# A change to a kernel

A Trainium2 kernel in raw Bass. Each change is traced through the code before it is run; then its result is given, and at the end why.

## The inputs

From the reference program:

~~~python
D_MODEL = 1024
BATCH = 1
SEQ = 128
DEPTH = 2
DEC_BATCH = 1
DEC_SEQ = 256
PAST_LEN = 128
GRID_W = 64
HEAD_DIM = 64
NA_HEADS = 4
NA_WIDTH = NA_HEADS * HEAD_DIM
NA_WIN_ROWS = 8
NA_WIN_COLS = 16
NA_QBLK_COLS = 16
NA_KBLK_COLS = NA_QBLK_COLS + NA_WIN_COLS
SC_WIDTH = 256
DA_HEADS = 4
DA_DIM = 64
DA_QK_WIDTH = 2 * DA_HEADS * DA_DIM
DA_V_WIDTH = DA_HEADS * 2 * DA_DIM
MIX_WIDTH = NA_WIDTH + SC_WIDTH + DA_V_WIDTH
IN_WIDTH = 3 * NA_WIDTH + 3 * SC_WIDTH + 2 * DA_QK_WIDTH + DA_V_WIDTH
IN_SPLITS = (NA_WIDTH, 2 * NA_WIDTH, 3 * NA_WIDTH,
             3 * NA_WIDTH + SC_WIDTH, 3 * NA_WIDTH + 2 * SC_WIDTH, 3 * NA_WIDTH + 3 * SC_WIDTH,
             3 * NA_WIDTH + 3 * SC_WIDTH + DA_QK_WIDTH, 3 * NA_WIDTH + 3 * SC_WIDTH + 2 * DA_QK_WIDTH)
QBLK = 128
ROPE_BASE = 10000.0
N_EXPERTS = 16
N_EXPERT_GROUPS = 4
EXPERTS_PER_GROUP = N_EXPERTS // N_EXPERT_GROUPS
TOP_K = 2
D_EXPERT = 256
DEEPNORM_ALPHA = (2 * DEPTH) ** 0.25
LN_EPS = 1e-5
def setup_inputs(seed: int = 0) -> dict:
    key = jax.random.key(seed)
    def nrm(i, shape, std):
        return jax.random.normal(jax.random.fold_in(key, i), shape, jnp.float32) * std
    D = D_MODEL
    return {
        "x_prompt": nrm(0, (BATCH, SEQ, D), 1.0),
        "x_sample": nrm(1, (DEC_BATCH, DEC_SEQ, D), 1.0),
        "cache_na_k": nrm(2, (DEC_BATCH, DEPTH, PAST_LEN, NA_HEADS, HEAD_DIM), 1.0),
        "cache_na_v": nrm(3, (DEC_BATCH, DEPTH, PAST_LEN, NA_HEADS, HEAD_DIM), 1.0),
        "cache_da_k": nrm(4, (DEC_BATCH, DEPTH, PAST_LEN, 2 * DA_HEADS, DA_DIM), 1.0),
        "cache_da_v": nrm(5, (DEC_BATCH, DEPTH, PAST_LEN, DA_HEADS, 2 * DA_DIM), 1.0),
        "c": nrm(6, (DEC_BATCH, D), 1.0),
        "c_ctx": nrm(7, (D,), 1.0),
        "w_mod": nrm(8, (DEPTH, D, 6 * D), 0.5 * D ** -0.5),
        "b_mod": nrm(9, (DEPTH, 6 * D), 0.02),
        "w_in": nrm(10, (DEPTH, D, IN_WIDTH), D ** -0.5),
        "na_rel_bias": nrm(11, (DEPTH, NA_HEADS, 2 * NA_WIN_ROWS - 1, 2 * NA_WIN_COLS - 1), 0.1),
        "sc_conv_w": nrm(12, (DEPTH, 3, SC_WIDTH), 3 ** -0.5),
        "sc_conv_b": nrm(13, (DEPTH, SC_WIDTH), 0.02),
        "da_lambda": nrm(14, (DEPTH, 4, DA_DIM), 0.1),
        "da_norm_g": 1.0 + nrm(15, (DEPTH, 2 * DA_DIM), 0.02),
        "w_out": nrm(16, (DEPTH, MIX_WIDTH, D), DEEPNORM_BETA * MIX_WIDTH ** -0.5),
        "ln1_g": 1.0 + nrm(17, (DEPTH, D), 0.02),
        "ln1_b": nrm(18, (DEPTH, D), 0.02),
        "w_router": nrm(19, (D, N_EXPERTS), D ** -0.5),
        "b_router": nrm(20, (N_EXPERTS,), 0.01),
        "moe_w1": nrm(21, (DEPTH, N_EXPERTS, D, D_EXPERT), D ** -0.5),
        "moe_w3": nrm(22, (DEPTH, N_EXPERTS, D, D_EXPERT), D ** -0.5),
        "moe_w2": nrm(23, (DEPTH, N_EXPERTS, D_EXPERT, D), DEEPNORM_BETA * D_EXPERT ** -0.5),
        "ln2_g": 1.0 + nrm(24, (DEPTH, D), 0.02),
        "ln2_b": nrm(25, (DEPTH, D), 0.02),
    }
def setup_inputs(seed=0):
    import zlib
    import numpy as np
    out = dict(_drawn_inputs(seed))
    spreads = {}
    factors = {'cache_na_k': 7.546,
     'cache_na_v': 6.631,
     'na_rel_bias': 64.0,
     'sc_conv_b': 30.94,
     'da_lambda': 4.216,
     'da_norm_g': 28.77,
     'b_router': 2.704}
    for name, (base, spread) in spreads.items():
        noise = np.random.default_rng([zlib.crc32(name.encode()), seed]).standard_normal(out[name].shape)
        drawn = base * np.exp(spread * noise) if base else spread * noise
        out[name] = __import__('jax').numpy.asarray(drawn.astype(out[name].dtype))
    for name, factor in factors.items():
        out[name] = (out[name] * factor).astype(out[name].dtype)
    return out
~~~

## The kernel

This version passes the check below. Parts that the changes do not touch are left out, as marked.

~~~python
from contextlib import ExitStack
import numpy as np
import concourse.bass as bass
from concourse import mybir
ALU = mybir.AluOpType
ACT = mybir.ActivationFunctionType
AX = mybir.AxisListType
F32 = mybir.dt.float32
BF16 = mybir.dt.bfloat16
U32 = mybir.dt.uint32
P = 128
D = 1024
KC = D // P
DEPTH = 2
TILES = 3
T = TILES * P
LAT = 2 * P
GRID_W = 64
DA_HEADS = 4
# ... lines 20 to 23 left out
DE = 256
# ... lines 25 to 35 left out
RING = 8
ITEM = 2048
N_MOD = 6
W_IN0, MODS0, W_OUT0, NEXT0, ITEMS = 0, 12, 28, 32, 40
T_FIRST, T_ACTIVE, T_COUNT, T_LAST, T_NONE, T_CODE, T_STOP, T_WHO = 0, 1, 2, 3, 4, 5, 21, 22
N_TAB = T_WHO + E
COLS = BLOCKS + 1
# ... lines 43 to 46 left out
VALUES = 3
KEY0 = VALUES * TILES
ROPES = 8
# ... lines 50 to 54 left out
(C_ID, C_SWAP, C_COS, C_SIN, C_MASK, C_LT4, C_NUM, C_TOK, C_PREV, C_ROWS, C_HALF, C_UTRI, C_IOTA) = (
    0, 128, 256, 512, 768, 832, 848, 880, 892, 1148, 1168, 1176, 1304)
N_KEPT = 1176
N_CONST = 1432
SLOT_BANK = {"A": 0, "B": 2, "C": 4, "D": 6, "E": 7}
STEPS = [("da", h, t) for h in range(DA_HEADS) for t in range(TILES)] + \
        [("na", h, t) for h in range(NA_HEADS) for t in range(TILES)]
N_STEPS = len(STEPS)
MIX_DELAY = 4
def projection_order():
    order = []
    for n in range(KEY0):
        if n == 0:
            order.append(("hT", 0))
        order.append(("proj", n))
        if n % VALUES == 0 and n // VALUES < TILES - 1:
            order.append(("xn", n // VALUES + 1))
        if n % VALUES == 1 and n // VALUES < TILES - 1:
# ... lines 73 to 80 stand in the diff
            order.append(("kout",))
    return order
def projected(n):
    return (n % VALUES, n // VALUES) if n < KEY0 else (VALUES + (n - KEY0) // 2, (n - KEY0) % 2)
def psum_plan():
    jobs, at = [], 0
# ... lines 87 to 94 stand in the diff
        if i + 2 < N_STEPS:
            jobs.append((("score", i + 2), "ABC"[(i + 2) % 3]))
        jobs.append((("probT", i), "D"))
        if i > 0:
            last, g, u = STEPS[i - 1]
            if u == 0:
                jobs.append((("out", last, g), "E"))
            if last == "da" and u == 2:
                jobs.append((("mod", 2 + g), "D"))
        if mixes < DA_HEADS and i == 3 * mixes + 2 + MIX_DELAY:
            jobs.append((("mixT", mixes), "D"))
            mixes += 1
    jobs += [(("y", t), "ABC"[t]) for t in range(TILES)]
    for t in range(TILES):
        jobs += [(("h2T", t), "ABC"[t]), (("logit", t), "E")]
    jobs.append(("place", "E"))
    jobs.append(("index", "D"))
    turn, plan = {s: 0 for s in SLOT_BANK}, {}
    for name, slot in jobs:
        assert name not in plan, name
        plan[name] = (slot, turn[slot])
        turn[slot] += 1
    return plan, turn
def hybrid_step_kernel(nc, walls, experts_in, x_in, cond_in, cache_in, bias_in, conv_in, lam_in, lamc_in, gain_in,
                       ln_in, router_in, brouter_in, bmod_in, bmod1_in, const_in,
                       y_prompt, y_sample, new_na_k, new_na_v, new_da_k, new_da_v):
    plan, turns = psum_plan()
# ... lines 122 to 124 left out
    with ExitStack() as ctx:
# ... lines 126 to 146 left out
        wide = sb("wide", [P, 1280])
# ... lines 148 to 150 left out
        const = sb("const", [P, N_KEPT])
# ... lines 152 to 165 left out
        on = head[:, T:2 * T].rearrange("p (t d) -> p t d", t=TILES)
        mrow1 = head[:, 0:512].rearrange("p (v n) -> p v n", v=2)
        sq = wide[:, 768:1152].rearrange("p (t d) -> p t d", t=TILES)
# ... lines 169 to 178 left out
        pair = wide[:, 0:1024].rearrange("p (b n) -> p b n", b=2)
        sel = v_sb[:, :, :].rearrange("p a b -> p (a b)").bitcast(BF16)[:, 0:2 * TILES * P]\
            .rearrange("p (c s) -> p c s", c=2 * TILES)
        where = sb("where", [P, 2 * TILES, 2, COLS], BF16)
# ... lines 183 to 187 left out
        tab = sb("tab", [P, N_TAB])
        tabu = sb("tabu", [P, N_TAB], U32)
        from_block = sb("from_block", [P, 2], U32)
# ... lines 191 to 197 stand in the diff
        xn = act_a
        h2 = shared[:, 0:3072].rearrange("p (t d) -> p t d", t=TILES)
        mix = tail[:, 0:TILES * D].rearrange("p (c t) -> p c t", c=8)
        hT = act_b.rearrange("p (k t) -> p k t", k=KC)
        kT = shared[:, 0:3072].rearrange("p (c t) -> p c t", c=6)
        qT = shared[:, 3072:7680].rearrange("p (c t) -> p c t", c=12)
# ... lines 204 to 213 left out
        ring_free = sem("ring_free")
        full = {s: sem(f"full_{s}") for s in SLOT_BANK}
# ... lines 216 to 225 left out
        pre_half, pre_full, pre_root, pre_rooted = (sem(f"pre_{n}") for n in ("half", "full", "root", "rooted"))
# ... lines 227 to 229 left out
        mod1_full, mod1_rows, mod1T_full, mod1_biased, mod1_ready = (
            sem(n) for n in ("mod1_full", "mod1_rows", "mod1T_full", "mod1_biased", "mod1_ready"))
        gate1_in, mod2_in, gate2_in = sem("gate1_in"), sem("mod2_in"), sem("gate2_in")
        roped = sem("roped")
        kout_ready, state_out = sem("kout_ready"), sem("state_out")
        bias_ready = sem("bias_ready")
        max_ready, prob_ready, av_done = sem("max_ready"), sem("prob_ready"), sem("av_done")
        ms_ready, rms_ready, on_ready, mix_sc = sem("ms_ready"), sem("rms_ready"), sem("on_ready"), sem("mix_sc")
        y_half = sem("y_half")
# ... lines 239 to 257 left out
        def bank(name, n=1):
            b = SLOT_BANK[plan[name][0]]
            return psum[:, b:b + n, :] if n > 1 else psum[:, b, :]
        def claim(eng, L, name):
            slot, turn = plan[name]
            eng.wait_ge(free[slot], L * turns[slot] + turn + 1)
        def produced(ins, name):
            ins.then_inc(full[plan[name][0]], 1)
        def await_product(eng, L, name):
            slot, turn = plan[name]
            eng.wait_ge(full[slot], L * turns[slot] + turn + 1)
        def read_out(ins, name):
            ins.then_inc(free[plan[name][0]], 1)
# ... lines 271 to 276 stand in the diff
            at = [0]
            def restart():
                at[0] = 0
                eng.sem_clear(done)
            def link(ins):
                at[0] += 1
                ins.then_inc(done, 1)
                eng.wait_ge(done, at[0])
            return restart, link
        ps_mod1 = psum[:, 6, :].rearrange("p (v n) -> p v n", v=2)
# ... lines 287 to 292 left out
        def stop_here(eng, name):
            eng.sem_inc(passed[name], 1)
        block = ctx.enter_context(nc.Block())
        @block.sync
        def _(sp):
# ... lines 298 to 302 left out
            sp.dma_start(const[:, :], const_in[:, 0:N_KEPT]).then_inc(const_in_s, 16)
            for t in (1, 2):
                sp.dma_start(x[:, t, :], x_in[t]).then_inc(x_in_s[t], 16)
            sp.dma_start(wide[:, 0:2 * P], const_in[:, N_KEPT:N_CONST]).then_inc(router_in_s, 16)
            sp.dma_start(routw[:, :, :], router_in).then_inc(router_in_s, 16)
            sp.dma_start(broute[:, :], brouter_in.partition_broadcast(P)).then_inc(router_in_s, 16)
            with sp.Fori(0, DEPTH) as L:
# ... lines 310 to 315 left out
                def fill(L, turn):
                    for s in range(RING):
                        sp.wait_ge(ring_free, L * ITEMS + turn * RING + (s + 1))
# ... lines 319 to 350 left out
                for r in range(2, E):
# ... lines 352 to 364 left out
                    with sp.Else():
                        if r >= BUFS:
                            sp.wait_ge(down_full, used)
                        sp.sem_inc(up_in[q], 16)
                        sp.sem_inc(down_in[q], 16)
        @block.tensor
        def _(pe):
# ... lines 372 to 399 stand in the diff
                    for c in range(2):
                        ins = pe.transpose(ps_mod1T[:, v, c, :], mrow1[:, v, c * P:(c + 1) * P], ident)
                ins.then_inc(mod1T_full, 1)
# ... lines 403 to 405 left out
            def project(L, n, w):
                name = ("proj", n)
                piece, part = projected(n)
                if piece not in w:
                    w[piece] = item(L, W_IN0 + piece).rearrange("p (k n) -> p k n", k=KC)
                if n < KEY0 and n % VALUES == 0:
                    await_read(pe, L, ("hT", part))
                claim(pe, L, name)
                for k in range(KC):
                    if n < KEY0:
                        ins = pe.matmul(bank(name)[:, 0:256], hT[:, k, part * P:(part + 1) * P], w[piece][:, k, :],
                                        start=(k == 0), stop=(k == KC - 1))
# ... lines 418 to 434 stand in the diff
                if i == 0:
                    pe.wait_ge(roped, L * 8 + 8)
                    await_read(pe, L, ("cacheT",))
                keys = slice(0, P) if t == 0 else slice(P, P + 384)
                nk = P if t == 0 else 384
                if kind == "da":
                    for m in range(2):
# ... lines 442 to 447 stand in the diff
                                    kT[r, KCH["nak"] + h // 2, keys], start=True, stop=True)
                produced(ins, ("score", i))
            def values(kind, h, t, kc):
# ... lines 451 to 456 left out
            def prob_transposes(L, i):
                kind, h, t = STEPS[i]
                pe.wait_ge(prob_ready, L * N_STEPS + i + 1)
                claim(pe, L, ("probT", i))
                transposes(("probT", i), 1 if t == 0 else 3, lambda k: probs[:, i % 3, 0, k * P:(k + 1) * P])
            def attend(L, i):
                kind, h, t = STEPS[i]
                name = ("out", kind, h)
                if i == 0:
                    for n in range(KEY0 - 3, KEY0):
                        await_read(pe, L, ("proj", n))
                if t == 0:
                    claim(pe, L, name)
                await_read(pe, L, ("probT", i))
                n = 1 if t == 0 else 3
                for kc in range(n):
                    v = values(kind, h, t, kc)
                    p = probT[:, i % 2, kc, :]
                    if kind == "da":
                        ins = pe.matmul(bank(name)[:, t * P:(t + 1) * P], p, v, start=(kc == 0), stop=(kc == n - 1),
                                        skip_group_check=True)
                    else:
# ... lines 479 to 487 stand in the diff
                    for h in range(DA_HEADS):
                        await_read(pe, L, ("mixT", h))
                        await_read(pe, L, ("out", "na", h))
                    pe.wait_ge(mix_sc, 2 * L + 2)
                claim(pe, L, name)
                y = bank(name, 2).rearrange("p a b -> p (a b)")
                for n in range(4):
                    w = item(L, W_OUT0 + n).rearrange("p (k n) -> p k n", k=KC)
# ... lines 496 to 509 stand in the diff
                transposes(("h2T", t), KC, lambda k: h2[:, t, :].rearrange("p (a k) -> p a k", k=KC)[:, :, k])
            def router(L, t):
                await_read(pe, L, ("h2T", t))
                claim(pe, L, ("logit", t))
                for k in range(KC):
                    ins = pe.matmul(bank(("logit", t))[:, 0:E], hT[:, k, t * P:(t + 1) * P], routw[:, k, :],
                                    start=(k == 0), stop=(k == KC - 1))
                produced(ins, ("logit", t))
# ... lines 518 to 536 left out
            def up_full_block(L, i, w):
                pe.wait_ge(xT_ready, i + L + 1)
                pe.wait_ge(hid_ready, i)
                for k in range(KC):
                    ins = pe.matmul(psD, xT[:, k * P:(k + 1) * P], w[:, 2 * DE * k:2 * DE * k + 2 * DE],
# ... lines 542 to 630 left out
            for s in SLOT_BANK:
                pe.sem_inc(free[s], 1)
            for s in (moe_done, up_full, hidT_full, down_full):
                pe.sem_inc(s, 1)
            pe.sem_inc(xT_full, 2)
# ... lines 636 to 639 left out
            with pe.Fori(0, DEPTH) as L:
                w = {}
                for kind, *rank in projection_order():
                    n = rank[0] if rank else 0
                    if kind == "hT":
# ... lines 645 to 652 stand in the diff
                        pe.wait_ge(layer_in_s, (L + 1) * 16 * 5)
                        claim(pe, L, ("cacheT",))
                        transposes(("cacheT",), 6, lambda c: cache[:, c * P:(c + 1) * P])
                    elif kind == "kout":
                        for k in range(KOUT_AT - 2, KOUT_AT):
                            await_read(pe, L, ("proj", KEY0 + k))
                        claim(pe, L, ("kout",))
                        transposes(("kout",), 6, lambda c: kT[:, c, 0:P])
# ... lines 661 to 663 left out
                for i, (kind, h, t) in enumerate(STEPS):
                    if i + 2 < N_STEPS:
                        score(L, i + 2)
                    prob_transposes(L, i)
                    if i > 0:
                        attend(L, i - 1)
                        if STEPS[i - 1][0] == "da" and STEPS[i - 1][2] == 2:
                            mod_vector(L, 2 + STEPS[i - 1][1])
                    if mixes < DA_HEADS and i == 3 * mixes + 2 + MIX_DELAY:
                        pe.wait_ge(on_ready, 4 * L + mixes + 1)
                        claim(pe, L, ("mixT", mixes))
                        transposes(("mixT", mixes), 3, lambda k: on[:, k, :])
                        mixes += 1
                attend(L, N_STEPS - 1)
                for t in range(TILES):
                    out_proj(L, t)
                with pe.If(L < DEPTH - 1):
                    claim(pe, L, "index")
                    first_mods(lambda j: item(L, NEXT0 + j), (range(4),))
# ... lines 683 to 717 left out
                for n in range(2 * TILES):
                    ins = pe.matmul(bank("index")[:, 0:2 * COLS], sel[:, n, :],
                                    where[:, n, :, :].rearrange("p a b -> p (a b)"),
                                    start=(n == 0), stop=(n == 2 * TILES - 1))
                produced(ins, "index")
                lead_rows(range(KC // 2, KC)).then_inc(xT_full, 1)
                pe.wait_ge(up_in[0], L * (E // BUFS) * 16 + 16)
                await_read(pe, L, "index")
# ... lines 726 to 733 left out
                pe.drain().then_inc(moe_done, 1)
        @block.scalar
        def _(act):
# ... lines 737 to 742 left out
            def modulated(t):
                src, c = bank(("hT", t), 2).rearrange("p a b -> p (a b)"), min(t, 1)
                for k in range(KC):
                    ins = act.activation(hT[:, k, t * P:(t + 1) * P], src[:, k * P:(k + 1) * P],
                                         ACT.Identity, scale=modT[:, c, 1, k:k + 1], bias=modT[:, c, 0, k:k + 1])
                return ins
            def modulate_first(layer):
                act.wait_ge(mod1_ready, layer + 1)
                await_product(act, layer, ("hT", 0))
                read_out(modulated(0), ("hT", 0))
            def project_out(L, n):
                name = ("proj", n)
                item, part = projected(n)
                piece, piece_half = PIECES[item]
                await_product(act, L, name)
                if piece in V_COL:
                    col = V_COL[piece] + 256 * piece_half
                    ins = act.activation(v_sb[:, part, col:col + 256], bank(name)[:, 0:256], copy)
                elif piece in KCH:
                    ins = act.activation(kT[:, KCH[piece] + 2 * piece_half + part, 0:T], bank(name)[:, 0:T], copy)
                else:
                    ins = act.activation(qT[:, QCH[piece] + 2 * piece_half + part, :], bank(name)[:, 0:T], copy,
                                         scale=SCALE if piece in ("daq", "naq") else 1.0)
                read_out(ins, name)
# ... lines 767 to 769 left out
            for s in (xT_ready, up_exp, hidT_ready):
                act.sem_inc(s, 1)
            act.sem_inc(yo_ready, 2)
            for b, n in enumerate((128, 128, 64)):
                act.sem_inc(yo_out[b], n)
            act.sem_inc(state_out, 16)
            pre_normalise(0, 0)
            modulate_first(0)
            with act.Fori(0, DEPTH) as L:
                restart()
                for kind, *rank in projection_order():
                    n = rank[0] if rank else 0
                    if kind == "hT" and n > 0:
                        await_product(act, L, (kind, n))
                        read_out(modulated(n), (kind, n))
                    elif kind == "xn":
                        pre_normalise(L, n)
                    elif kind == "proj":
                        project_out(L, n)
                    elif kind == "cacheT":
# ... lines 790 to 792 left out
                        await_product(act, L, name)
                        read_out(act.activation(kT[:, :, 384:512], bank(name, 2).rearrange("p a b -> p (a b)")[:, 0:768]
                                                .rearrange("p (c t) -> p c t", c=6), copy), name)
                        await_read(act, L, name)
                        act.dma_start(new_da_v[L], v_sb[:, 0, 0:512]).then_inc(state_out, 16)
                        act.dma_start(new_na_v[L], v_sb[:, 0, 512:768]).then_inc(state_out, 16)
                    elif kind == "kout":
                        name = ("kout",)
                        await_product(act, L, name)
                        read_out(act.activation(kout[:, :], bank(name, 2).rearrange("p a b -> p (a b)")[:, 0:768], copy), name)
                        await_read(act, L, name)
                        act.dma_start(new_da_k[L], kout[:, 0:512]).then_inc(state_out, 16)
                        act.dma_start(new_na_k[L], kout[:, 512:768]).then_inc(state_out, 16)
                def exps(i):
                    kind, h, t = STEPS[i]
                    nk = P if t == 0 else 384
                    act.wait_ge(max_ready, N_STEPS * L + i + 1)
                    if i >= 3:
                        await_product(act, L, ("probT", i - 3))
                    n = 2 if kind == "da" else 1
                    for m in range(n):
                        src = bank(("score", i), 2)[:, m, 0:nk]
                        ins = act.activation(probs[:, i % 3, m, 0:nk], src, ACT.Exp, bias=mxs[:, i % 3, m:m + 1],
                                             accum_out=rsum[:, i % 3, m:m + 1])
                    read_out(ins, ("score", i))
                def probT_out(i):
                    kind, h, t = STEPS[i]
                    n = 1 if t == 0 else 3
# ... lines 821 to 827 stand in the diff
                    kind, h, t = STEPS[i]
                    name = ("out", kind, h)
                    await_product(act, L, name)
                    if kind == "da":
                        if h:
                            act.wait_ge(on_ready, 4 * L + h)
                        read_out(act.activation(osb[:, :, :], bank(name)[:, 0:T].rearrange("p (t d) -> p t d", t=TILES),
                                                copy), name)
                        await_read(act, L, name)
# ... lines 837 to 839 left out
                    else:
                        r = slice(DH * (h % 2), DH * (h % 2) + DH)
                        read_out(act.activation(mix[r, h // 2, :], bank(name)[r, 0:T], copy), name)
# ... lines 843 to 849 left out
                for i in range(N_STEPS):
                    if i + 1 < N_STEPS:
# ... lines 852 to 857 left out
                    if mixes < DA_HEADS and i == 3 * mixes + 2 + MIX_DELAY:
                        name = ("mixT", mixes)
                        await_product(act, L, name)
                        read_out(act.activation(mix[:, 4 + mixes, :], bank(name)[:, 0:T], copy), name)
                        mixes += 1
                head_out(N_STEPS - 1)
                def h2T_out(t):
                    name = ("h2T", t)
                    await_product(act, L, name)
# ... lines 867 to 870 left out
                def logit_exps(t):
                    name = ("logit", t)
                    await_product(act, L, name)
# ... lines 874 to 916 left out
                def block_out(after, j, half_block):
                    def stored(n, strips):
                        rows, width = P // strips, min(n, 512)
                        def through(b):
# ... lines 921 to 924 left out
                            for c in range(D // width):
                                at = c * width if strips == 1 else 0
                                top = 0 if strips == 1 else rows * c
                                act.dma_start(moe_d[bass.ds(j * P, rows), width * c:width * c + width],
                                              yo[b][top:top + rows, at:at + width]).then_inc(yo_out[b], 16)
                            if strips < 4:
                                act.sem_inc(yo_out[b], 32)
# ... lines 932 to 973 left out
        def _(dve):
            restart, link = chain(dve, dve_done)
            tt, ts, stt = dve.tensor_tensor, dve.tensor_scalar, dve.scalar_tensor_tensor
            def norm_stats(L, n, src):
                for half_n in range(2):
                    ins = dve.bn_stats(stats[:, n % 3, half_n, :], src[:, 512 * half_n:512 * half_n + 512])
# ... lines 980 to 984 left out
            def pre_stats(t, layer):
# ... lines 986 to 989 left out
                dve.sem_inc(pre_full, 1)
                dve.bn_aggr(mv[:, 3 + t, :], stats[:, 3 + t, :, :].rearrange("p a b -> p (a b)")).then_inc(pre_mv, 1)
            def mod_out(L, v):
                name = ("mod", v)
                if v == 2:
                    dve.wait_ge(bmod_in_s, 64 * (L + 1))
                await_product(dve, L, name)
                if v == 4:
                    link(stt(mrow[:, v - 2, :], bank(name)[:, 0:256], 1.0, mrow[:, v - 2, :], ALU.add, ALU.add))
                else:
                    link(tt(mrow[:, v - 2, :], bank(name)[:, 0:256], mrow[:, v - 2, :], ALU.add))
                dve.sem_inc(free[plan[name][0]], 1)
                dve.sem_inc(mrow_ready, 1)
            link(dve.memset(tab[:, :], 1.0))
            link(dve.memset(tab[:, T_NONE:T_NONE + 1], 0.0))
            dve.sem_inc(hid_ready, 1)
            dve.sem_inc(gained, 1)
            dve.sem_inc(silu_step, 3)
# ... lines 1008 to 1014 left out
            tt(condT[:, :, 0:2], condv[:, :, :].rearrange("p c k -> p k c"),
               conds[:, 0, :, :].rearrange("p c k -> p k c"), ALU.mult).then_inc(cond_ready, 1)
            dve.wait_ge(x_in_s[0], 16)
            pre_stats(0, 0)
            def first_mods_rows(layer):
                dve.wait_ge(mod1_full, layer + 1)
                dve.tensor_copy(mrow1[:, :, :], ps_mod1).then_inc(mod1_rows, 1)
            def first_mods_out(layer, b):
                dve.wait_ge(mod1T_full, layer + 1)
                for c in range(2):
                    for v in range(2):
                        ins = tt(modT[:, c, v, :].rearrange("p (g h) -> p g h", h=2),
# ... lines 1027 to 1038 left out
            dve.tensor_copy(constb[:, 0:P], wide[:, 0:P]).then_inc(constb_ready, 1)
            dve.memset(constb[:, P:2 * P], 1.0).then_inc(constb_ready, 1)
            dve.tensor_copy(constb[:, 2 * P:3 * P], wide[:, P:2 * P]).then_inc(constb_ready, 1)
            dve.wait_ge(constb_ready, 3)
            with dve.Fori(0, DEPTH) as L:
                restart()
                dve.wait_ge(layer_in_s, (L + 1) * 16 * 5)
                link(tt(wide[:, 0:128].rearrange("p (a b) -> p a b", a=2), lamv[:, 0:3:2, :], lamv[:, 1:4:2, :], ALU.mult))
# ... lines 1047 to 1060 stand in the diff
                link(tt(lams[:, 5:6], lams[:, 4:5], lamc[:, 0:1], ALU.add))
                link(ts(gain[:, :], gain[:, :], lamc[:, 1:2], None, ALU.mult))
                def conv(c):
                    z, o = wide[:, 0:T], wide[:, T:2 * T]
                    link(tt(z, qT[:, QCH["scc"] + c, :], qT[:, QCH["scx"] + c, :], ALU.mult))
# ... lines 1066 to 1069 left out
                    link(tt(mix[:, 2 + c, :], o, qT[:, QCH["scb"] + c, :], ALU.mult))
                    dve.sem_inc(mix_sc, 1)
                for n in range(CONV0, CONV1):
                    await_read(dve, L, ("proj", KEY0 + n))
                conv(0)
                conv(1)
                def row_max(i):
                    kind, h, t = STEPS[i]
                    nk = P if t == 0 else 384
                    name = ("score", i)
                    await_product(dve, L, name)
                    if kind == "da":
                        ins = dve.tensor_reduce(mxs[:, i % 3, :], bank(name, 2)[:, :, 0:nk], AX.X, ALU.max, negate=True)
                    else:
                        if t > 0:
# ... lines 1085 to 1087 left out
                            link(tt(bank(name)[:, 0:LAT], bank(name)[:, 0:LAT],
                                    bias[:, h, s0:s0 + 4, :].rearrange("p a b -> p (a b)"), ALU.add))
                        ins = dve.tensor_reduce(mxs[:, i % 3, 0:1], bank(name)[:, 0:nk], AX.X, ALU.max, negate=True)
                    ins.then_inc(max_ready, 1)
                def probabilities(i):
                    kind, h, t = STEPS[i]
                    nk = P if t == 0 else 384
                    await_read(dve, L, ("score", i))
# ... lines 1096 to 1105 left out
                def head_scale(h):
                    dve.wait_ge(rms_ready, 4 * L + h + 1)
                    if h:
                        await_product(dve, L, ("mixT", h - 1))
# ... lines 1110 to 1112 left out
                    dve.sem_inc(on_ready, 1)
                row_max(0)
                row_max(1)
                for i in range(N_STEPS):
# ... lines 1117 to 1119 left out
                    if i + 2 < N_STEPS:
# ... lines 1121 to 1133 left out
                def gain_bias(t, n):
                    centred(t, n, x[:, t, :], ln_b[:, 0, :])
                    link(scaled(L, n, x[:, t, :], ln_b[:, 1, :]))
                    dve.sem_inc(gained, 1)
                def first_residual(t):
                    name = ("y", t)
                    await_product(dve, L, name)
                    ins = tt(wide[:, 0:D], bank(name, 2).rearrange("p a b -> p (a b)"), gate_b[:, min(t, 1), :], ALU.mult)
                    read_out(ins, name)
                    await_read(dve, L, name)
                    residual(t, wide[:, 0:D])
                    norm_stats(L, 3 + 2 * t, x[:, t, :])
                def last_residual(half_n):
                    name, t = ("y", 2), 2
                    if half_n == 0:
                        dve.wait_ge(y_half, L + 1)
                    else:
                        await_product(dve, L, name)
                    c = slice(512 * half_n, 512 * half_n + 512)
                    ins = tt(wide[:, c], bank(name, 2)[:, half_n, :], gate_b[:, 1, c], ALU.mult)
                    if half_n == 0:
                        link(ins)
                    else:
                        read_out(ins, name)
                        await_read(dve, L, name)
                    link(stt(x[:, t, c], x[:, t, c], ALPHA, wide[:, c], ALU.mult, ALU.add))
# ... lines 1160 to 1200 left out
                for t in range(TILES):
                    await_read(dve, L, ("logit", t))
# ... lines 1203 to 1222 left out
                await_product(dve, L, "place")
# ... lines 1224 to 1226 left out
                await_read(dve, L, "place")
# ... lines 1228 to 1276 left out
                dve.sem_inc(sel_ready, 1)
# ... lines 1278 to 1288 left out
                dve.sem_inc(who_ready, 1)
                link(dve.tensor_reduce(tab[:, T_ACTIVE:T_ACTIVE + 1], active, AX.X, ALU.add))
                link(dve.tensor_reduce(tab[:, T_COUNT:T_COUNT + 1], blocks, AX.X, ALU.add))
                await_product(dve, L, "index")
                src = bank("index")[:, 0:2 * COLS]
# ... lines 1294 to 1315 left out
                dve.sem_inc(table_ready, 1)
# ... lines 1317 to 1323 left out
                dve.sem_inc(kind_ready, 1)
# ... lines 1325 to 1360 left out
                dve.sem_inc(gates_ready, 1)
# ... lines 1362 to 1369 left out
        def _(pool):
# ... lines 1371 to 1374 left out
            def pre_rstd_of(layer, t):
# ... lines 1376 to 1381 left out
                pool.sem_inc(pre_rooted, 1)
# ... lines 1383 to 1400 left out
            pool.sem_inc(gcol_ready, 1)
            with pool.Fori(0, DEPTH) as L:
# ... lines 1403 to 1408 left out
                pool.tensor_tensor(flat, flat, const[:, C_MASK:C_MASK + GRID_W].rearrange("p (u c) -> p u c", u=1)
                                   .broadcast_to([P, 6 * NA_HEADS, GRID_W]), ALU.add).then_inc(bias_ready, 1)
                with pool.If(L < 1):
                    pool.wait_ge(ln_in_s, 16)
                    pool.wait_ge(roped, 8)
# ... lines 1414 to 1419 left out
                    stop_here(pool, "pool")
                    link(pool.tensor_scalar(msr[:, 1, :], msr[:, 0, :], 1.0 / P, EPS, ALU.mult, ALU.add))
                    pool.tensor_tensor(msr[:, 2, :], msr[:, 1, :], half[:, 0:3], ALU.pow).then_inc(rms_ready, 1)
# ... lines 1423 to 1429 stand in the diff
                    rstd(L, n)
                pool.wait_ge(h2_ready, 3 * L + 3)
                stop_here(pool, "pool")
# ... lines 1433 to 1438 left out
                def second_gather(b):
                    pool.wait_ge(xT_full, first + L + 1)
                    await_read(pool, L, "index")
# ... lines 1442 to 1448 left out
                pool.sem_inc(gcol_ready, 1)
# ... lines 1450 to 1491 left out
def _constants():
    c = np.zeros((P, N_CONST), np.float32)
    p = np.arange(P)
    c[:, C_ID:C_ID + P] = np.eye(P)
    c[p, C_SWAP + (p ^ 16)] = 1.0
    j = p % 64
    inv = (np.float32(10000.0) ** (-np.arange(16, dtype=np.float32) / 16)).astype(np.float32)
    t = np.arange(LAT)
# ... lines 1500 to 1506 stand in the diff
    c[:, C_UTRI:C_UTRI + P] = p[:, None] < p[None, :]
    c[:, C_IOTA:C_IOTA + P] = p[None, :]
    jj, ii = np.meshgrid(np.arange(4), np.arange(4), indexing="ij")
    c[:, C_LT4:C_LT4 + 16] = (ii < jj).reshape(1, 16)
    c[:, C_NUM:C_NUM + 32] = np.arange(32)
    r = np.arange(E)
    c[:, C_PREV:C_PREV + E * E] = (r[None, :] < r[:, None]).reshape(1, E * E)
    c[:, C_ROWS:C_ROWS + BLOCKS - 1] = P * np.arange(1, BLOCKS)
    c[:, C_HALF:C_HALF + 6] = HALF * np.arange(6)
# ... lines 1516 to 1519 left out
def _experts(w1, w3, w2):
    up = np.stack([w1.reshape(DEPTH, E, P, KC, 2, P), w3.reshape(DEPTH, E, P, KC, 2, P)], axis=5)
    down = w2.reshape(DEPTH, E, 2, P, D).transpose(0, 1, 3, 2, 4)
    return np.concatenate([up.reshape(DEPTH, E, P, -1), down.reshape(DEPTH, E, P, -1)], axis=3).reshape(DEPTH * E, P, EXPERT)
def _weights(w_mod, w_in, w_out):
    walls = np.empty((DEPTH * ITEMS, P, ITEM), np.float32)
    for l in range(DEPTH):
        at = RING + l * ITEMS
        m = w_mod[l].reshape(P, KC, N_MOD, D)
        for v in range(2):
            cols = m[:, :, v].reshape(P, KC, P, 4, 2).transpose(3, 0, 1, 4, 2).reshape(4, P, ITEM)
            walls[at - RING + 4 * v:at - RING + 4 * v + 4] = cols
        for v in range(2, N_MOD):
            for g in range(4):
                walls[at + MODS0 + 4 * (v - 2) + g] = m[:, :, v, 256 * g:256 * g + 256].reshape(P, ITEM)
        wi = w_in[l].reshape(P, KC, -1)
        for n, (piece, half) in enumerate(PIECES):
            col = PIECE_COL[piece] + 256 * half
            walls[at + W_IN0 + n] = wi[:, :, col:col + 256].reshape(P, ITEM)
# ... lines 1539 to 1558 left out
    ins = {
        "weights": _weights(a(w_mod), a(w_in), a(w_out)),
        "experts": _experts(a(moe_w1), a(moe_w3), a(moe_w2)),
        "x": np.concatenate([a(x_prompt)[0], a(x_sample)[0]]).reshape(TILES, P, D),
        "cond": np.stack([a(c_ctx), a(c)[0]]).reshape(2, P, KC).transpose(1, 0, 2),
        "cache": cache,
# ... lines 1565 to 1576 left out
    ins = {k: np.ascontiguousarray(v) for k, v in ins.items()}
# ... lines 1578 to 1587 left out
~~~

## The check

Each version is built for the chip and then run in the instruction-level simulator with its race detector on. The run must end, and the outputs must be finite and agree with the reference within bounds. A version can fail by a data race, a semaphore race, a deadlock, NaN or inf, wrong values, a read of memory that it has not written, or a refusal by the build. The simulator fills memory that was never written with NaN and refuses most reads of bytes that still belong to an earlier tile.

## Change 1, to the kernel above

~~~diff
--- before.py
+++ after.py
@@ -73,8 +73,6 @@
             order.append(("hT", n // VALUES + 1))
     for n in range(2 * (len(PIECES) - VALUES)):
         order.append(("proj", KEY0 + n))
-        if 0 < n <= ROPES:
-            order.append(("rope", n - 1))
         if n == CACHE_AT:
             order.append(("cacheT",))
         if n == KOUT_AT:
@@ -87,8 +85,8 @@
     for name in projection_order():
         if name[0] == "xn":
             continue
-        jobs.append((name, "DE"[name[1] % 2] if name[0] == "rope" else "BCA"[at % 3]))
-        at += name[0] != "rope"
+        jobs.append((name, "BCA"[at % 3]))
+        at += 1
     jobs += [(("score", 0), "A"), (("score", 1), "B")]
     mixes = 0
     for i, (kind, h, t) in enumerate(STEPS):
@@ -191,7 +189,6 @@
         gates = sb("gates", [P, 2, TILES])
         psum = ctx.enter_context(nc.psum_tensor("psum", [P, 8, 512], F32))
         ident = const[:, C_ID:C_ID + P]
-        swap = const[:, C_SWAP:C_SWAP + P]
         cos_t = const[:, C_COS:C_COS + LAT]
         sin_t = const[:, C_SIN:C_SIN + LAT]
         utri, ones, iota = constb[:, 0:P], constb[:, P:2 * P], constb[:, 2 * P:3 * P]
@@ -271,6 +268,12 @@
         def await_read(eng, L, name):
             slot, turn = plan[name]
             eng.wait_ge(free[slot], L * turns[slot] + turn + 2)
+        def await_attended(eng, L, i):
+            kind, h, t = STEPS[i]
+            if t == 2:
+                await_product(eng, L, ("out", kind, h))
+            else:
+                eng.wait_ge(av_done, 2 * (N_STEPS // 3 * L + i // 3) + t + 1)
         def before_last(L):
             return L.with_bounds(min_val=0, max_val=DEPTH - 2)
         def chain(eng, done):
@@ -372,28 +375,38 @@
             def item(L, j):
                 pe.wait_ge(arrived[j % RING], (L * (ITEMS // RING) + (j // RING + 2)) * 16)
                 return ring[:, j % RING, :]
+            unreleased = [0]
+            def release_with(ins):
+                if unreleased[0]:
+                    ins.then_inc(ring_free, unreleased[0])
+                    unreleased[0] = 0
             def transposes(name, n, src):
                 out = bank(name, 2).rearrange("p a b -> p (a b)") if n > 4 else bank(name)
                 for k in range(n):
                     ins = pe.transpose(out[:, k * P:(k + 1) * P], src(k), ident)
+                    if k < n - 1:
+                        release_with(ins)
                 produced(ins, name)
             def mod_vector(L, v):
                 claim(pe, L, ("mod", v))
-                column_groups(bank(("mod", v))[:, 0:256], range(4), lambda g: item(L, MODS0 + 4 * (v - 2) + g))
-                pe.drain().then_inc(full[plan[("mod", v)][0]], 1)
+                produced(column_groups(bank(("mod", v))[:, 0:256], range(4),
+                                       lambda g: item(L, MODS0 + 4 * (v - 2) + g)), ("mod", v))
+                unreleased[0] = 1
             def column_groups(out, groups, items):
                 w = [items(g).rearrange("p (k n) -> p k n", k=KC) for g in groups]
                 for k in range(KC):
                     for n, g in enumerate(groups):
                         ins = pe.matmul(out[32 * g:32 * g + 32, :], condT[:, k, :], w[n][:, k, :],
                                         start=(k == 0), stop=(k == KC - 1), skip_group_check=True)
-                        if k == KC - 1:
+                        if k == KC - 1 and n < len(groups) - 1:
                             ins.then_inc(ring_free, 1)
+                return ins
             def first_mods(items, waves):
-                column_groups(ps_mod1[:, 0, :], range(4), items)
-                for groups in waves:
-                    column_groups(ps_mod1[:, 1, :], groups, lambda g: items(4 + g))
-                pe.drain().then_inc(mod1_full, 1)
+                column_groups(ps_mod1[:, 0, :], range(4), items).then_inc(ring_free, 1)
+                for groups in waves[:-1]:
+                    column_groups(ps_mod1[:, 1, :], groups, lambda g: items(4 + g)).then_inc(ring_free, 1)
+                column_groups(ps_mod1[:, 1, :], waves[-1], lambda g: items(4 + g)).then_inc(mod1_full, 1)
+                pe.drain().then_inc(ring_free, 1)
             def first_mods_T(layer):
                 pe.wait_ge(mod1_rows, layer + 1)
                 for v in range(2):
@@ -418,17 +431,11 @@
                     else:
                         ins = pe.matmul(bank(name)[:, 0:T], w[piece][:, k, part * P:(part + 1) * P], hT[:, k, :],
                                         start=(k == 0), stop=(k == KC - 1))
+                    if k == 0:
+                        release_with(ins)
+                produced(ins, name)
                 if part == (TILES if n < KEY0 else 2) - 1:
-                    ins.then_inc(ring_free, 1)
-                    pe.drain().then_inc(full[plan[name][0]], 1)
-                else:
-                    produced(ins, name)
-            def rope(L, c):
-                await_read(pe, L, ("proj", KEY0 + c))
-                claim(pe, L, ("rope", c))
-                src = kT[:, c, :] if c < 4 else qT[:, c - 4, :]
-                ins = pe.matmul(bank(("rope", c))[:, 0:LAT], swap, src[:, P:P + LAT], start=True, stop=True)
-                produced(ins, ("rope", c))
+                    unreleased[0] = 1
             def score(L, i):
                 kind, h, t = STEPS[i]
                 claim(pe, L, ("score", i))
@@ -442,6 +449,8 @@
                         r = slice(DH * m, DH * m + DH)
                         ins = pe.matmul(bank(("score", i), 2)[:, m, 0:nk], qT[r, QCH["daq"] + h, t * P:(t + 1) * P],
                                         kT[r, KCH["dak"] + h, keys], start=True, stop=True)
+                        if m == 0:
+                            release_with(ins)
                 else:
                     r = slice(DH * (h % 2), DH * (h % 2) + DH)
                     ins = pe.matmul(bank(("score", i))[:, 0:nk], qT[r, QCH["naq"] + h // 2, t * P:(t + 1) * P],
@@ -479,9 +488,10 @@
                         r = slice(DH * (h % 2), DH * (h % 2) + DH)
                         ins = pe.matmul(bank(name)[r, t * P:(t + 1) * P], v, p, start=(kc == 0), stop=(kc == n - 1),
                                         skip_group_check=True)
-                ins.then_inc(av_done, 1)
                 if t == 2:
-                    pe.drain().then_inc(full[plan[name][0]], 1)
+                    produced(ins, name)
+                else:
+                    ins.then_inc(av_done, 1)
             def out_proj(L, t):
                 name = ("y", t)
                 if t == 0:
@@ -496,14 +506,16 @@
                     for k in range(KC):
                         ins = pe.matmul(y[:, 256 * n:256 * n + 256], mix[:, k, t * P:(t + 1) * P], w[:, k, :],
                                         start=(k == 0), stop=(k == KC - 1), skip_group_check=True)
-                    if t == 2:
+                        if k == 0:
+                            release_with(ins)
+                    if t == 2 and n == 1:
+                        ins.then_inc(y_half, 1)
+                        unreleased[0] = 1
+                    elif t == 2 and n < 3:
                         ins.then_inc(ring_free, 1)
-                    if t == 2 and n == 1:
-                        pe.drain().then_inc(y_half, 1)
+                produced(ins, name)
                 if t == 2:
-                    pe.drain().then_inc(full[plan[name][0]], 1)
-                else:
-                    produced(ins, name)
+                    pe.drain().then_inc(ring_free, 1)
             def router_T(L, t):
                 pe.wait_ge(h2_ready, 3 * L + t + 1)
                 claim(pe, L, ("h2T", t))
@@ -645,8 +657,6 @@
                         pe.wait_ge(pre_xn, 3 * L + n + 1)
                         claim(pe, L, (kind, n))
                         transposes((kind, n), KC, lambda k: xn[:, n, :].rearrange("p (a k) -> p a k", k=KC)[:, :, k])
-                    elif kind == "rope":
-                        rope(L, n)
                     elif kind == "proj":
                         project(L, n, w)
                     elif kind == "cacheT":
@@ -821,7 +831,7 @@
                     name = ("probT", i)
                     await_product(act, L, name)
                     if i >= 2:
-                        act.wait_ge(av_done, N_STEPS * L + i - 1)
+                        await_attended(act, L, i - 2)
                     read_out(act.activation(probT[:, i % 2, 0:n, :],
                                             bank(name)[:, 0:n * P].rearrange("p (k t) -> p k t", k=n), copy), name)
                 def head_out(i):
@@ -1047,14 +1057,13 @@
                 for a in range(2):
                     dve.tensor_reduce(lams[:, a:a + 1], wide[:, 64 * a:64 * a + 64], AX.X, ALU.add).then_inc(lam_dot, 1)
                 dve.wait_ge(lam_dot, 2 * L + 2)
-                for c in range(8):
-                    name = ("rope", c)
-                    await_product(dve, L, name)
+                for c in range(ROPES):
+                    await_read(dve, L, ("proj", KEY0 + c))
                     src = (kT[:, c, :] if c < 4 else qT[:, c - 4, :])[:, P:P + LAT]
-                    ins = tt(wide[:, 0:LAT], bank(name)[:, 0:LAT], sin_t, ALU.mult)
-                    read_out(ins, name)
+                    link(tt(wide[:, 0:LAT], src, sin_t, ALU.mult))
                     link(tt(src, src, cos_t, ALU.mult))
-                    tt(src, src, wide[:, 0:LAT], ALU.add).then_inc(roped, 1)
+                    link(dve.stream_shuffle(wide[:, LAT:2 * LAT], wide[:, 0:LAT], [lane ^ 16 for lane in range(32)]))
+                    tt(src, src, wide[:, LAT:2 * LAT], ALU.add).then_inc(roped, 1)
                     dve.wait_ge(roped, 8 * L + c + 1)
                 dve.wait_ge(lam_exp, L + 1)
                 link(tt(lams[:, 4:5], lams[:, 2:3], lams[:, 3:4], ALU.subtract))
@@ -1423,7 +1432,7 @@
                 pool.wait_ge(mod_stored, (L + 1) * 8 * 16)
                 stop_here(pool, "pool")
                 pool.dma_start(gate_b[:, :, :], mod_d[:, 0, :].partition_broadcast(P)).then_inc(gate1_in, 16)
-                pool.wait_ge(av_done, N_STEPS * (L + 1))
+                await_attended(pool, L, N_STEPS - 1)
                 stop_here(pool, "pool")
                 pool.dma_start(mod2_b[:, :, :, :], mod_d[:, 1:3, :].partition_broadcast(P)).then_inc(mod2_in, 16)
                 for n in range(3, 9):
@@ -1500,7 +1509,7 @@
     pos = np.where((j // 32 == 0)[:, None], t[None, :] // GRID_W, t[None, :] % GRID_W).astype(np.float32)
     ang = pos * inv[j % 16][:, None]
     c[:, C_COS:C_COS + LAT] = np.cos(ang)
-    c[:, C_SIN:C_SIN + LAT] = np.where((j % 32 < 16)[:, None], -np.sin(ang), np.sin(ang))
+    c[:, C_SIN:C_SIN + LAT] = np.where((j % 32 < 16)[:, None], np.sin(ang), -np.sin(ang))
     qc, kc = p % GRID_W, np.arange(GRID_W)
     w0 = np.clip(qc - 8, 0, GRID_W - 16)[:, None]
     c[:, C_MASK:C_MASK + GRID_W] = np.where((kc >= w0) & (kc < w0 + 16), 0.0, MASKED)
~~~

### Trace

1. Hunks in order.
 - `projection_order`: the "rope" entries go.
 - `psum_plan`: rope jobs leave D and E; the others keep "BCA"[at % 3].
 - `swap` alias removed.
 - `await_attended` added: full[E] or `av_done`.
 - PE: `unreleased`/`release_with` move ring_free increments onto later matmuls or transposes; several drains go from `mod_vector`, `first_mods`, `project`, `attend`, `out_proj`; `rope` is deleted.
 - `attend`: `av_done` only for t<2, full[E] for t=2.
 - ACT probT_out and the pool use `await_attended`.
 - DVE: the rope loop multiplies by sin first, then `stream_shuffle` into wide[:, 256:512], then adds.
 - Host: the sign of C_SIN is flipped.

2. Is the rope arithmetic still the same? Before: src[p]·cos[p] + src[p^16]·sin[p], with sin negative for p%32<16. Now the shuffle delivers src[p^16]·s'[p^16]. For p=3, lane 19 holds s' = `-np.sin(ang)`, the old sign at p=3. For p=20, lane 4 holds +sin, again the old sign. The angle uses j//32 and j%16, and flipping bit 4 alters neither. The xor of 16 stays inside a 32-lane quadrant, and all four quadrants want the same permutation. Equal values.

3. Is the shuffle legal? Input and output are fp32 SBUF, [128, 256], both starting at partition 0 and in disjoint columns. The Trainium skill's VectorE page lists STREAM_SHUFFLE as a 32-way permute running at 1×. It does not state the builder's argument rules; the mask has 32 entries in 0..31. The other ops use two SBUF inputs starting in quadrant 0, so nothing differs in start quadrant.

4. Do the DVE operations order themselves? Product into wide[:, 0:256]: `link`. src·cos in place: `link`, after the sin product has read src. Shuffle: `link`. Add: `.then_inc(roped, 1)` and a wait for 8L+c+1. For c=0 the earlier reader of wide[:, 0:128] is the lambda reduction, closed by `dve.wait_ge(lam_dot, 2 * L + 2)`. For c=1 the shuffle rewrites 256:512 after the wait on roped. For c=7 the value is 8L+8, which score(0) awaits. Each engine-local dependency has a real semaphore.

5. Is wide[:, 256:512] free of foreign readers? The constants DMA fills only 0:256. `sq` starts at 768. `pair` covers 0:1024, and its uses are left out. The old code already wrote 0:256 here, and conv soon after writes 0:768. 256:512 is now touched earlier within the same DVE stream; no printed line reads it from another engine at that time.

6. Who guarantees src? ACT writes kT[:, c, 0:384] or qT[:, c-4, :] and then frees ("proj", KEY0+c). DVE waits `await_read(dve, L, ("proj", KEY0 + c))`, the condition the removed PE function used. free[slot] of turn+2 cannot arrive early: each later turn claims the earlier one's release. Concurrent PE reading is kout on kT[:, c, 0:P], columns 0..127; DVE changes 128..383. cacheT's copy writes 384..511. Disjoint.

7. Removed PE waits: did anything depend on rope's await_read? score(0) waits roped, which covers the eight chunks, and cacheT. na chunks are evacuated by ACT under BCA; score 0, 1 and 2 claim A, B and C after every earlier turn there is read. So na scores from i=12 are covered by those claims.

8. Are banks 6 and 7 safe without rope as first tenant? `ps_mod1` is bank 6. The first D job is now probT 0, the first E job out/da/0. Both come after hT(0), which ACT modulated after mod1_ready, itself after DVE read `ps_mod1`. Later in the layer `claim(pe, L, "index")` precedes the bank's reuse by `first_mods`. The plan recalculates turns from the same table, so claims stay consistent.

9. Does ring_free still total 40 per layer? Twelve W_IN items: each sets unreleased=1 once. A mod vector: groups 0..2 increment, group 3 is pending: 4×4=16. out_proj t=2: n=0 increments, n=1 pending and released at n=2 k=0, n=2 increments, n=3 by the drain: 4. first_mods with one wave: 3+1, then 3, then the drain: 8. Total 40. With more pre-loop waves, each non-last wave also increments on its last group.

10. Could a pending release be overwritten or lost? W_IN: the next project releases at k=0, or the intervening cacheT transpose does. After the last piece, score(0) is da and releases at m=0. mod 2 at i=3: no mixT there, so score(6) at i=4 releases, being da. mods 3, 4, 5 at i=6, 9, 12: mixT 0, 1, 2 follow at once, with three transposes, so k=0 releases. out_proj starts with zero pending and ends with zero, so the Python counter matches across the Fori body.

11. Does any instruction carry two increments? transposes release only at k<n-1; project releases at k=0 and produces at k=7; score releases at m=0 and produces at m=1; column_groups leaves its last matmul clean for the caller; out_proj's n=1 matmul carries y_half only, and n=3 carries only full. One each.

12. Is a release or product too early without the drain? The Trainium skill's TensorE page states matmuls complete in program order, and increments attached to an engine instruction fire on completion. So the increment on the last matmul covers earlier column groups, and one on a later matmul covers the ring item's reads.

13. Can late release deadlock? A pending project item holds one of eight slots while the next item sits in another. At mod 2, item 15's release waits on score(6), whose claim of A needs exps(3), hence max_ready 4. score(3) is issued at i=1, and DVE issues row_max 0 and 1 first and then one per step, so row_max(3) needs nothing of mod 2's DVE work in the printed order. The fill order around lines 319 to 350 is left out. mixT waits on on_ready; its data comes from out/da. No cycle shows.

14. av_done counts: N_STEPS=24, two per head, 16 per layer. i=0: 1. i=1: 2. i=2: full[E] of out/da/0. i=13 (group 4, t=1), L=1: 2·(8+4)+1+1=26; actual 16+8+2=26. The pool's i=23 awaits out/na/3, the last attend of the layer. Both printed waiters were converted. Whether a left-out line waits on av_done is not shown.

15. Does probT's buffer stay protected? probT_out(i) overwrites slot i%2 after attend(i-2). For i=4 that is full[E] by attend(2)'s last matmul. PE issues attend(2) at its i=3, before probT 4 is transposed. ACT's head_out frees E after the same product; no self-wait arises.

16. Weighing: no certain fault. The riskiest new accesses are the in-place rope on src, closed by `await_read(dve, L, ("proj", KEY0 + c))`, and the shuffle's wide[:, 256:512], closed by `link`. Residual doubt lies in the shuffle's build rules and in left-out users of `wide`. The forecast is a pass.

Verdict before the run: it passes the check (chance of passing: 83 in 100).

### Result

The version passed the check. It also gave the right result on a Trainium2 chip.

## Why change 1 passed

A near version failed with a semaphore race:

~~~text
SemaphoreRace: SP (I-198) waits for semaphore $108 ring_free >= 38, which can be met by PE (I-2073) (incremented it to 38) and also by DVE (I-5289) (incremented it to 39): on hardware the wait may pass after either.
~~~

From that version to this one (the hunks that bear on the fault; 2 others are left out):

~~~diff
--- before.py
+++ after.py
@@ -376,8 +376,15 @@
                 pe.wait_ge(arrived[j % RING], (L * (ITEMS // RING) + (j // RING + 2)) * 16)
                 return ring[:, j % RING, :]
+            unreleased = [0]
+            def release_with(ins):
+                if unreleased[0]:
+                    ins.then_inc(ring_free, unreleased[0])
+                    unreleased[0] = 0
             def transposes(name, n, src):
                 out = bank(name, 2).rearrange("p a b -> p (a b)") if n > 4 else bank(name)
                 for k in range(n):
                     ins = pe.transpose(out[:, k * P:(k + 1) * P], src(k), ident)
+                    if k < n - 1:
+                        release_with(ins)
                 produced(ins, name)
             def mod_vector(L, v):
@@ -385,4 +392,5 @@
                 produced(column_groups(bank(("mod", v))[:, 0:256], range(4),
                                        lambda g: item(L, MODS0 + 4 * (v - 2) + g)), ("mod", v))
+                unreleased[0] = 1
             def column_groups(out, groups, items):
                 w = [items(g).rearrange("p (k n) -> p k n", k=KC) for g in groups]
@@ -399,4 +407,5 @@
                     column_groups(ps_mod1[:, 1, :], groups, lambda g: items(4 + g)).then_inc(ring_free, 1)
                 column_groups(ps_mod1[:, 1, :], waves[-1], lambda g: items(4 + g)).then_inc(mod1_full, 1)
+                pe.drain().then_inc(ring_free, 1)
             def first_mods_T(layer):
                 pe.wait_ge(mod1_rows, layer + 1)
@@ -423,5 +432,9 @@
                         ins = pe.matmul(bank(name)[:, 0:T], w[piece][:, k, part * P:(part + 1) * P], hT[:, k, :],
                                         start=(k == 0), stop=(k == KC - 1))
+                    if k == 0:
+                        release_with(ins)
                 produced(ins, name)
+                if part == (TILES if n < KEY0 else 2) - 1:
+                    unreleased[0] = 1
             def score(L, i):
                 kind, h, t = STEPS[i]
@@ -437,4 +450,6 @@
                         ins = pe.matmul(bank(("score", i), 2)[:, m, 0:nk], qT[r, QCH["daq"] + h, t * P:(t + 1) * P],
                                         kT[r, KCH["dak"] + h, keys], start=True, stop=True)
+                        if m == 0:
+                            release_with(ins)
                 else:
                     r = slice(DH * (h % 2), DH * (h % 2) + DH)
@@ -492,9 +507,14 @@
                         ins = pe.matmul(y[:, 256 * n:256 * n + 256], mix[:, k, t * P:(t + 1) * P], w[:, k, :],
                                         start=(k == 0), stop=(k == KC - 1), skip_group_check=True)
+                        if k == 0:
+                            release_with(ins)
                     if t == 2 and n == 1:
                         ins.then_inc(y_half, 1)
+                        unreleased[0] = 1
                     elif t == 2 and n < 3:
                         ins.then_inc(ring_free, 1)
                 produced(ins, name)
+                if t == 2:
+                    pe.drain().then_inc(ring_free, 1)
             def router_T(L, t):
                 pe.wait_ge(h2_ready, 3 * L + t + 1)
@@ -746,6 +766,4 @@
                 piece, piece_half = PIECES[item]
                 await_product(act, L, name)
-                if part == (TILES if n < KEY0 else 2) - 1:
-                    act.sem_inc(ring_free, 1)
                 if piece in V_COL:
                     col = V_COL[piece] + 256 * piece_half
@@ -987,5 +1005,4 @@
                     dve.wait_ge(bmod_in_s, 64 * (L + 1))
                 await_product(dve, L, name)
-                dve.sem_inc(ring_free, 1)
                 if v == 4:
                     link(stt(mrow[:, v - 2, :], bank(name)[:, 0:256], 1.0, mrow[:, v - 2, :], ALU.add, ALU.add))
@@ -1012,5 +1029,4 @@
             def first_mods_rows(layer):
                 dve.wait_ge(mod1_full, layer + 1)
-                dve.sem_inc(ring_free, 1)
                 dve.tensor_copy(mrow1[:, :, :], ps_mod1).then_inc(mod1_rows, 1)
             def first_mods_out(layer, b):
@@ -1141,8 +1157,6 @@
                     if half_n == 0:
                         dve.wait_ge(y_half, L + 1)
-                        dve.sem_inc(ring_free, 1)
                     else:
                         await_product(dve, L, name)
-                        dve.sem_inc(ring_free, 1)
                     c = slice(512 * half_n, 512 * half_n + 512)
                     ins = tt(wide[:, c], bank(name, 2)[:, half_n, :], gate_b[:, 1, c], ALU.mult)
~~~

The risky part is handing ring slots back. `fill` counts them on one semaphore, `sp.wait_ge(ring_free, L * ITEMS + turn * RING + (s + 1))`, so the n-th increment must always mean the n-th item. An item's last matmul often already signals its product, so its release needs another carrier.

Here every printed increment stays on PE. `unreleased[0] = 1` hands the release to a later PE instruction through `ins.then_inc(ring_free, unreleased[0])`; at the end of `first_mods` and of `out_proj` for t=2, `pe.drain().then_inc(ring_free, 1)` carries it. The Trainium skill states that matmuls complete in program order and that an engine-attached increment fires on completion, so the count follows the items.

The near version sent those releases through consumers, for example `dve.sem_inc(ring_free, 1)` after `dve.wait_ge(y_half, L + 1)`, while PE went on to `elif t == 2 and n < 3`. Counting 8 items before the loop, 12 of W_IN and 16 of mods gives 36. PE's n=0 makes 37; PE's n=2 can then make 38 before DVE's release for n=1 makes 39. That matches the reported pair: a wait for 38 that either engine can meet. The rule comes from the message: one wait must not be satisfiable by either of two engines' unordered increments.

The trace in hindsight. The forecast was right. Steps 9 to 12 decided it: they follow each pending release to a later PE instruction and cite in-order matmul completion, though no step asks outright whether a second engine still increments `ring_free`. Step 9's "Total 40" per layer holds for layer 0; the first_mods call stands under `pe.If(L < DEPTH - 1)`, so the printed lines of layer 1 give 12 + 16 + 4 = 32. Step 1 is loose where it lets drains go from `first_mods`: that function keeps one drain, which now carries `ring_free` in place of `mod1_full`. Two recounts agree: 26 for `av_done` at i=13, and mods at i = 3, 6, 9, 12. Step 13 rested partly on the left-out fill order, step 5 on unseen users of `wide`, step 14 on unseen `av_done` waiters. The pass settles these for the simulator, and the build accepted `stream_shuffle`; the chip run gave the right result.

To carry over. When drains are removed and a slot's release moves to another instruction, check that the increments of that counting semaphore come in item order, and that each increment a wait does not count is ordered after that wait or after the increments it counts; keeping them all on one in-order engine, attached to its matmuls, transposes or drains, is one way. A release through a consumer engine can let a later item's increment meet an earlier item's wait.
